# Differential-attention and mLSTM block followed by a gated spatial MLP block

A Trainium2 kernel in Tile, and a series of changes to it. Each change is traced through the code, then its result is given.

Each projection multiplies its activations by one 512-column entry of `UNITS`; `Unit` takes the entries in order, and weights are split into high and low float32r pieces that `need` prefetches through `raw`, `wh` and `wl`. Every projection step (`Unit.mm`) calls `tick`, which runs the functions queued by `later` and, on ticks not marked `quiet` (open ticks), lets `pump` advance the generator at `bg[0]`, so gates, convolution, mLSTM, attention and output transposes are interleaved with the projections. `attention` ends head h at its step 4h + 6, and `head_norm` then takes its remaining parts 2, 5 and 9 ticks later, on `hn` tags with `bufs=2`; `drain` pumps without advancing the tick. Large SBUF tiles share named single-buffer slots such as `B0`, `V1` and `W1`, and a new tenant waits until the old one's last reader is done. All five engines stand under `tc.manual_schedule`, so each keeps the order of the code, and data and slot dependencies order the engines against one another.

## The kernel

This version passes the check below.

~~~python
from concourse import bass as _bass
from concourse import mybir as _my
from concourse.masks import make_identity
F32 = _my.dt.float32
F32R = _my.dt.float32r
BF16 = _my.dt.bfloat16
AF = _my.ActivationFunctionType
ALU = _my.AluOpType
AX = _my.AxisListType
P = 128
T = 512
NT = T // P
D = 1024
ND = D // P
EPS = 1e-6
LAM_INIT = 0.8 - 0.6 * 1.0
NEG = -3.0e38
WARM = 13
WARM2 = 4
WB = 9
ATT = ((4, 4, 5, 5), (5, 5, 6, 6))
MLS = 3
YW, YS = 1, 2
R1, R2, R3 = 4, 5, 4
AHEAD = 7
DA_Q, DA_K, DA_V, DA_Z = 0, 1024, 2048, 3072
ML_QK, ML_V, ML_I, ML_O, ML_Z = 4096, 5120, 6144, 6152, 7176
C_DAG, C_MLG, C_CW, C_CB, C_SG, C_N = 0, 1, 3, 35, 43, 59
def hybrid_kernel(tc, x, pre_g0, w_in0, b_ig, b_fg, conv_w, conv_b, lq1, lk1, lq2, lk2,
                  da_g, ml_g, w_out0, post_g0, pre_g1, w_in1, sg_g, w_sp, b_sp, w_out1,
                  post_g1, out):
    nc = tc.nc
    x = x[0]
    out = out[0]
    PSUM = _bass.MemoryType.PSUM
    from contextlib import ExitStack
    with ExitStack() as ctx:
        big = ctx.enter_context(tc.tile_pool(name="big", bufs=1))
        wk = ctx.enter_context(tc.tile_pool(name="wk", bufs=1))
        ps = ctx.enter_context(tc.tile_pool(name="ps", bufs=1, space=PSUM))
        dr = ctx.enter_context(tc.tile_pool(name="dr", bufs=1, space=_bass.MemoryType.DRAM))
        def slot(tag, name, dtype=F32, shape=(P, 4, 512)):
            return big.tile(list(shape), dtype, name=name, tag=tag)
        def pst(tag, name):
            return ps.tile([P, 512], F32, name=name, tag=tag, bufs=2 if tag == "s" else 1)
        def st(n, name):
            return wk.tile([P, n], F32, name=name, tag=f"st{n}", bufs=6)
        ident = wk.tile([P, P], F32, name="ident")
        make_identity(nc, ident)
        tri = wk.tile([P, P], F32, name="tri")
        nc.gpsimd.memset(tri, 0.0)
        nc.gpsimd.affine_select(out=tri, in_=tri, pattern=[[-1, P]], compare_op=ALU.is_ge,
                                fill=NEG, base=0, channel_multiplier=1)
        ones = wk.tile([P, P], F32, name="ones")
        nc.vector.memset(ones, 1.0)
        mhalf = wk.tile([P, 8], F32, name="mhalf")
        nc.vector.memset(mhalf, -0.5)
        def rstd_of(dst, ssum, n, k):
            nc.vector.tensor_scalar(dst, ssum, 1.0 / n, EPS, ALU.mult, ALU.add)
            nc.gpsimd.tensor_tensor(dst, dst, mhalf[:, :k], ALU.pow)
        xt = {}
        def load_x(i, engs):
            xt[i] = wk.tile([P, 2, 512], F32, name=f"x{i}", tag="p", bufs=2)
            for hf in range(2):
                engs[hf].dma_start(xt[i][:, hf, :],
                                   x[i * P:(i + 1) * P, hf * 512:(hf + 1) * 512])
        rows = wk.tile([P, P], F32, name="rows", tag="sz", bufs=2)
        v8 = lambda a, k: a.rearrange("(k p) -> k p", k=k)
        nc.scalar.preload_act_table(AF.Square)
        xt[0] = wk.tile([P, 2, 512], F32, name="x0", tag="p", bufs=2)
        nc.sync.dma_start(xt[0], x[0:P, :].rearrange("p (h d) -> p h d", h=2))
        gb0 = wk.tile([P, D], F32, name="gb0", tag="pg")
        nc.sync.dma_start(gb0, pre_g0.partition_broadcast(P))
        g0 = [gb0[:, :512], gb0[:, 512:]]
        warm = wk.tile([P, 512], BF16, name="warm", tag="aT", bufs=2)
        nc.vector.memset(warm, 0.0)
        wps = pst("t", "wps")
        def warm_up(n):
            for _ in range(n):
                nc.tensor.matmul(wps, lhsT=warm[:, :P], rhs=warm, start=True, stop=True)
        warm_up(WARM)
        cols = wk.tile([P, C_N], F32, name="cols")
        dag = wk.tile([P, 1], F32, name="dag")
        def load_rows():
            for r, k, a in ((C_DAG, 1, v8(da_g, 1)),
                            (C_MLG, 2, v8(ml_g, 2)),
                            (C_CW, 32, conv_w.rearrange("j (k p) -> (j k) p", k=8)),
                            (C_CB, 8, v8(conv_b, 8)), (C_SG, 16, v8(sg_g, 16))):
                nc.sync.dma_start(rows[r:r + k, :], a)
        def other_cols():
            cps = pst("t", "cps1")
            nc.tensor.transpose(cps[:, :C_N], rows[:C_N, :], ident[:C_N, :C_N])
            nc.vector.tensor_copy(cols, cps[:, :C_N])
            nc.vector.tensor_scalar(dag, cols[:, C_DAG:C_DAG + 1], 1.0 - LAM_INIT, None, ALU.mult)
        def col(i):
            return cols[:, i:i + 1]
        up = lambda n: list(range(n))
        kmap = [g * 4 + b for g in (0, 2, 3, 1) for b in range(4)]
        UNITS = ([(w_in0, c, up(8)) for c in
                  (ML_V, ML_QK + 512, ML_QK, ML_V + 512, DA_V, DA_K, DA_Q, DA_V + 512, ML_O,
                   DA_K + 512, DA_Q + 512, ML_O + 512, DA_Z, ML_Z, ML_Z + 512, DA_Z + 512)]
                 + [(w_out0, c, kmap) for c in (0, 512)]
                 + [(w_in1, 2048 + 512 * j, up(8)) for j in range(4)]
                 + [(w_in1, o + 512 * j, up(8)) for j in range(4) for o in (0, 4096)]
                 + [(w_out1, c, up(16)) for c in (0, 512)])
        STREAM = [(u, n) for u, (_, _, ks) in enumerate(UNITS) for n in range(len(ks))]
        on_pool = set()
        pieces = {}
        state = {"next": 0, "raw": None, "unit": 0}
        def load_raw(u, n):
            w, c0, ks = UNITS[u]
            raw = wk.tile([P, 2, 512], F32, name=f"raw{u}_{n}", tag="raw", bufs=3)
            nc.sync.dma_start(raw, w[ks[n] * P:(ks[n] + 2) * P, c0:c0 + 512]
                              .rearrange("(k p) n -> p k n", p=P))
            state["raw"] = raw
        def split_next():
            if state["next"] >= len(STREAM):
                return
            u, n = STREAM[state["next"]]
            state["next"] += 1
            if n % 2 == 0:
                load_raw(u, n)
            raw = state["raw"]
            wh = wk.tile([P, 512], F32R, name=f"wh{u}_{n}", tag="wh", bufs=WB)
            wl = wk.tile([P, 512], F32R, name=f"wl{u}_{n}", tag="wl", bufs=WB)
            nc.scalar.copy(wh, raw[:, n % 2, :])
            eng = nc.gpsimd if (u, n) in on_pool else nc.vector
            eng.tensor_tensor(wl, raw[:, n % 2, :], wh, ALU.subtract)
            pieces[u, n] = (wh, wl)
        def need(g):
            while state["next"] < min(g, len(STREAM)):
                split_next()
        clock = {"t": 0, "due": [], "next": 0, "quiet": False}
        bg = []
        def later(dt, fn):
            clock["due"].append((clock["t"] + dt, fn))
        def tick():
            clock["t"] += 1
            due = clock["due"]
            clock["due"] = [d for d in due if d[0] > clock["t"]]
            for t, fn in due:
                if t <= clock["t"]:
                    fn()
            if bg and clock["t"] >= clock["next"] and not clock["quiet"]:
                pump()
        class Unit:
            def __init__(self, kind, ah, al):
                self.u = state["unit"]
                state["unit"] += 1
                self.kind, self.ah, self.al = kind, ah, al
                self.ks = UNITS[self.u][2]
                self.base = STREAM.index((self.u, 0))
                self.outs = None
            def mm(self, i, n):
                need(self.base + n + 1)
                if self.outs is None:
                    self.outs = [ps.tile([P, 512], F32, name=f"pj{self.u}_{m}", tag="pj", bufs=4)
                                 for m in range(4)]
                wh, wl = pieces[self.u, n]
                a_h, a_l = self.ah(self.ks[n]), self.al(self.ks[n])
                sl = slice(i * P, (i + 1) * P)
                if self.kind == "nat":
                    ops = ((a_h[:, sl], wh), (a_h[:, sl], wl), (a_l[:, sl], wh))
                else:
                    ops = ((wh[:, sl], a_h), (wh[:, sl], a_l), (wl[:, sl], a_h))
                for m, (a, b) in enumerate(ops):
                    nc.tensor.matmul(self.outs[i], lhsT=a, rhs=b, start=(n == 0 and m == 0),
                                     stop=(n == len(self.ks) - 1 and m == 2))
                tick()
        def project(kind, ah, al, consumer, tail=2, quiet=None):
            un = Unit(kind, ah, al)
            nk = len(un.ks)
            for n in range(0, nk - tail, 2):
                for i in range(4):
                    un.mm(i, n)
                    un.mm(i, n + 1)
                    if i % 2 == 0:
                        need(min(un.base + n + AHEAD + i // 2, un.base + max(n + AHEAD, nk) + 9))
            if quiet is not None:
                for i in range(4):
                    un.mm(i, nk - 2)
                    if i % 2 == 0:
                        need(un.base + nk - 2 + AHEAD + i // 2)
                tail = 1
                clock["quiet"] = True
                nc.scalar.preload_act_table(quiet)
            for i in range(4):
                for n in range(nk - tail, nk):
                    un.mm(i, n)
                    if tail > 2:
                        need(un.base + nk - tail + WB + (n - nk + tail if i == 3 else 0))
                if tail == 2 and i % 2 == 0:
                    need(un.base + nk - 2 + AHEAD + i // 2)
                consumer(i, un.outs[i])
            clock["quiet"] = False
        def norm_transpose(i, xns, hT, lT, hf, nm):
            b = pst("s", f"xnT{i}{hf}_{nm}")
            for k in range(4):
                nc.tensor.transpose(b[:, k * P:(k + 1) * P], xns[:, hf, k * P:(k + 1) * P], ident)
            o_h = hT[hf][:, :, i * P:(i + 1) * P]
            src = b[:].rearrange("p (k t) -> p k t", k=4)
            nc.scalar.copy(o_h, src)
            nc.vector.tensor_tensor(lT[hf][:, :, i * P:(i + 1) * P], src, o_h, ALU.subtract)
        def sumsq(dst, src, n=512):
            junk = wk.tile([P, 1024], BF16, name="junk", tag="junk", bufs=1)
            nc.scalar.activation(junk[:, :n], src, AF.Square, accum_out=dst)
        hT = [slot(f"H{k}", f"hT{k}", F32R) for k in range(2)]
        lT = [slot(f"H{k + 2}", f"lT{k}", F32R) for k in range(2)]
        def stats0(i):
            ss = st(1, f"ss_{i}")
            sumsq(ss, xt[i][:].rearrange("p h d -> p (h d)"), 1024)
            rs = st(1, f"rs{i}_a")
            rstd_of(rs, ss, D, 1)
            return rs
        def scale0(i, rs):
            xn = wk.tile([P, 2, 512], F32, name=f"xn{i}_a", tag="mt", bufs=2)
            for hf in range(2):
                nc.vector.scalar_tensor_tensor(xn[:, hf, :], xt[i][:, hf, :], rs, g0[hf],
                                               ALU.mult, ALU.mult)
            return xn
        ah0 = lambda k: hT[k // 4][:, k % 4, :]
        al0 = lambda k: lT[k // 4][:, k % 4, :]
        def new_mv(p):
            t = slot(f"W{p}", f"mv{p}", F32, (P, 4, 2, 258))
            nc.gpsimd.memset(t[:, :, :, 256:258], 1.0)
            return t
        mv = [new_mv(0)]
        def mlv_consumer(p):
            def f(i, o):
                nc.scalar.copy(mv[p][:, i, :, 0:256], o[:].rearrange("p (h d) -> p h d", h=2))
            return f
        on_pool.update((n // 8, n % 8) for n in (1, 3, 5, 7, 9, 11, 13, 15))
        on_pool.update((18, n) for n in (1, 3, 5, 7))
        un0 = Unit("nat", ah0, al0)
        c0_ = mlv_consumer(0)
        xn = scale0(0, stats0(0))
        norm_transpose(0, xn, hT, lT, 0, 0)
        need(1)
        load_x(1, (nc.sync, nc.sync))
        warm_up(2)
        norm_transpose(0, xn, hT, lT, 1, 0)
        need(4)
        warm_up(WARM2)
        for i in range(NT):
            for n in range(8):
                un0.mm(i, n)
                if i == 0:
                    need(n + 4 if n < 5 else 8)
                else:
                    need(un0.base + 8 + (1 if i < 3 else n - 1))
                if i + 1 < NT:
                    if n == 0:
                        rs = stats0(i + 1)
                    if n == 3:
                        xn = scale0(i + 1, rs)
                        if i + 2 < NT:
                            load_x(i + 2, (nc.sync, nc.sync))
                    if n == 5:
                        norm_transpose(i + 1, xn, hT, lT, 0, 0)
                    if n == 7:
                        norm_transpose(i + 1, xn, hT, lT, 1, 0)
                    if i == 2 and n == 2:
                        load_rows()
            c0_(i, un0.outs[i])
        other_cols()
        N0 = slot("N0", "n0misc", F32, (P, 2048))
        wif = wk.tile([P, 8, 8], F32, name="wif")
        nc.sync.dma_start(wif, w_in0[:, ML_I:ML_I + 8].rearrange("(k p) g -> p k g", p=P))
        bif = wk.tile([P, 8], F32, name="bif")
        nc.sync.dma_start(bif[:, 0:4], b_ig.partition_broadcast(P))
        nc.sync.dma_start(bif[:, 4:8], b_fg.partition_broadcast(P))
        lv = wk.tile([P, 4, 64], F32, name="lv", tag="aT", bufs=2)
        for n, a in enumerate((lq1, lk1, lq2, lk2)):
            nc.sync.dma_start(lv[:, n, :], a.partition_broadcast(P))
        gi = wk.tile([P, 16], F32, name="gi")
        xf = wk.tile([P, 16], F32, name="xf")
        rw = N0[:16, 1100:1100 + 6 * P].rearrange("p (a b) -> p a b", a=6)
        igr, bcum, rr, cm, negM, lenm = (rw[:, a, :] for a in range(6))
        nMb = slot("B0", "nMb")
        mpb = wk.tile([P, 33], F32, name="mpb")
        decay = wk.tile([P, 16], F32, name="decay")
        rcol = wk.tile([P, 16], F32, name="rcol")
        enm = wk.tile([P, 16], F32, name="enm")
        wcol = wk.tile([P, 16], F32, name="wcol")
        lam = wk.tile([P, 1], F32, name="lam")
        def gates():
            wifs = wk.tile([P, 8, 16], F32R, name="wifs")
            nc.scalar.copy(wifs[:, :, 0:8], wif)
            nc.vector.tensor_tensor(wifs[:, :, 8:16], wif, wifs[:, :, 0:8], ALU.subtract)
            fold = wk.tile([16, 8], F32, name="fold")
            nc.vector.tensor_tensor(fold, ident[:16, 0:8], ident[:16, 8:16], ALU.add)
            gT = pst("s", "gT")
            for k in range(8):
                for n, b in enumerate((ah0, al0)):
                    nc.tensor.matmul(gT[:16, :], lhsT=wifs[:, k, :], rhs=b(k),
                                     start=(k == 0 and n == 0), stop=(k == 7 and n == 1))
            grow = N0[:16, 0:512]
            nc.vector.tensor_copy(grow, gT[:16, :])
            yield
            gps = pst("s", "gps")
            for c in range(4):
                nc.tensor.matmul(gps[:, c * 8:c * 8 + 8], lhsT=grow[:, c * P:(c + 1) * P],
                                 rhs=fold, start=True, stop=True)
            gview = gps[:, 0:32].rearrange("p (c g) -> p c g", c=4)
            for dst, o in ((gi, 0), (xf, 4)):
                nc.vector.tensor_tensor(dst[:].rearrange("p (c h) -> p c h", c=4),
                                        gview[:, :, o:o + 4],
                                        bif[:, o:o + 4].unsqueeze(1).to_broadcast([P, 4, 4]),
                                        ALU.add)
            ee = st(16, "ee")
            nc.vector.tensor_scalar(ee, xf, -1.0, None, ALU.mult)
            nc.vector.tensor_tensor(ee, ee, xf, ALU.min)
            nc.scalar.activation(ee, ee, AF.Exp)
            sa = st(16, "sa")
            nc.vector.tensor_scalar(sa, ee, 2.0, None, ALU.add)
            nc.vector.reciprocal(sa, sa)
            nc.vector.tensor_tensor(sa, sa, ee, ALU.mult)
            s2_ = st(16, "s2_")
            nc.vector.tensor_tensor(s2_, sa, sa, ALU.mult)
            acc = st(16, "acc")
            nc.vector.tensor_scalar(acc, s2_, 2.0 / 19, None, ALU.mult)
            for o in (17, 15, 13, 11, 9, 7, 5, 3):
                nc.vector.scalar_tensor_tensor(acc, acc, 2.0 / o, s2_, ALU.add, ALU.mult)
            nc.vector.scalar_tensor_tensor(acc, acc, 2.0, sa, ALU.add, ALU.mult)
            lf = st(16, "lf")
            nc.vector.scalar_tensor_tensor(lf, xf, 0.0, acc, ALU.min, ALU.subtract)
            ldot = st(2, "ldot")
            for n in range(2):
                nc.vector.tensor_tensor(lv[:, 2 * n, :], lv[:, 2 * n, :], lv[:, 2 * n + 1, :],
                                        ALU.mult)
                nc.vector.tensor_reduce(ldot[:, n:n + 1], lv[:, 2 * n, :], axis=AX.X, op=ALU.add)
            nc.scalar.activation(ldot, ldot, AF.Exp)
            nc.vector.tensor_scalar(lam, ldot[:, 0:1], ldot[:, 1:2], LAM_INIT, ALU.subtract, ALU.add)
            yield
            yield
            rps = pst("s", "rps")
            nc.tensor.transpose(rps[:16, 0:P], gi, ident)
            nc.tensor.transpose(rps[:16, P:2 * P], lf, ident)
            nc.vector.tensor_copy(igr, rps[:16, 0:P])
            nc.vector.tensor_copy(cm, rps[:16, P:2 * P])
            nc.vector.tensor_tensor_scan(bcum, ones[:16, :], cm, 0.0, ALU.mult, ALU.add)
            nc.vector.tensor_tensor(rr, igr, bcum, ALU.subtract)
            zrow = wk.tile([16, P], F32, name="zrow")
            nc.vector.memset(zrow, 0.0)
            nc.vector.tensor_tensor_scan(cm, zrow, rr, NEG, ALU.add, ALU.max)
            yield
            cp2 = pst("s", "cp2")
            nc.tensor.transpose(cp2[:1, 0:16], bcum[:, P - 1:P], ident[:16, :16])
            nc.tensor.transpose(cp2[:1, 16:32], cm[:, P - 1:P], ident[:16, :16])
            blR = wk.tile([1, 32], F32, name="blR")
            nc.vector.tensor_copy(blR, cp2[:1, 0:32])
            mrow = wk.tile([1, 32], F32, name="mrow")
            nc.vector.memset(mrow, 0.0)
            for c in range(4):
                nc.vector.tensor_tensor(mrow[:, 16 + 4 * c:20 + 4 * c], mrow[:, 4 * c:4 * c + 4],
                                        blR[:, 16 + 4 * c:20 + 4 * c], ALU.max)
                if c < 3:
                    nc.vector.tensor_tensor(mrow[:, 4 * c + 4:4 * c + 8],
                                            mrow[:, 16 + 4 * c:20 + 4 * c],
                                            blR[:, 4 * c:4 * c + 4], ALU.add)
            yield
            mps = pst("s", "mps")
            nc.tensor.matmul(mps[:, 0:32], lhsT=ones[0:1, :], rhs=mrow, start=True, stop=True)
            nc.tensor.matmul(mps[:16, 32:33], lhsT=mrow[:, 0:16], rhs=ones[0:1, 0:1],
                             start=True, stop=True)
            nc.vector.tensor_copy(mpb[:, 0:32], mps[:, 0:32])
            nc.vector.tensor_copy(mpb[:16, 32:33], mps[:16, 32:33])
            nc.vector.tensor_tensor(decay, mpb[:, 0:16], mpb[:, 16:32], ALU.subtract)
            nc.scalar.activation(decay, decay, AF.Exp)
            nc.vector.tensor_scalar(negM, cm, mpb[:16, 32:33], -1.0, ALU.max, ALU.mult)
            nc.vector.tensor_tensor(lenm, negM, bcum, ALU.subtract)
            scr = dr.tile([16, P], F32, name="scr")
            nc.gpsimd.dma_start(scr, negM)
            nc.gpsimd.dma_start(nMb[:].rearrange("p a b -> p (a b)"),
                                scr[:].rearrange("j l -> (j l)").partition_broadcast(P))
            yield
            tps = pst("s", "tps")
            nc.tensor.transpose(tps[:, 0:16], rr, ident[:16, :16])
            nc.tensor.transpose(tps[:, 16:32], lenm, ident[:16, :16])
            nc.vector.tensor_copy(rcol, tps[:, 0:16])
            nc.scalar.activation(enm, tps[:, 16:32], AF.Exp)
            nc.vector.tensor_tensor(wcol, rcol, mpb[:, 16:32], ALU.subtract)
            nc.scalar.activation(wcol, wcol, AF.Exp)
            yield
        def pump():
            while bg:
                try:
                    clock["next"] = clock["t"] + (next(bg[0]) or 4)
                    break
                except StopIteration:
                    bg.pop(0)
        def drain(g):
            while g in bg:
                pump()
        mq = slot("M0", "mq")
        mk = slot("M1", "mk")
        xp = slot("W1", "xp", F32, (P, 4, 516))
        nc.gpsimd.memset(xp[:, :, 0:3], 0.0)
        def conv_in(i, o):
            nc.scalar.copy(xp[:, i, 3:515], o)
        def conv(dst, blk0, scale):
            for i in range(4):
                b = blk0 + i
                t = wk.tile([P, 512], F32, name=f"cv{b}", tag="tm", bufs=2)
                nc.vector.tensor_scalar(t, xp[:, i, 0:512], col(C_CW + b), None, ALU.mult)
                for j in range(1, 4):
                    nc.vector.scalar_tensor_tensor(t, xp[:, i, j:j + 512], col(C_CW + j * 8 + b), t,
                                                   ALU.mult, ALU.add)
                nc.scalar.activation(dst[:, i, :], t, AF.Silu, bias=col(C_CB + b))
                if scale is not None:
                    nc.gpsimd.tensor_scalar(dst[:, i, :], dst[:, i, :], scale, None, ALU.mult)
                yield
        gg = gates()
        bg.append(gg)
        project("tr", ah0, al0, conv_in)
        drain(gg)
        ck = conv(mk, 4, None)
        bg.append(ck)
        project("tr", ah0, al0, conv_in)
        drain(ck)
        cq = conv(mq, 0, P ** -0.5)
        bg.append(cq)
        mv.append(None)
        def mlv2(i, o):
            if i == 0:
                drain(cq)
                mv[1] = new_mv(1)
            mlv_consumer(1)(i, o)
        project("nat", ah0, al0, mlv2)
        Cst = N0[:, 0:1032].rearrange("p (h d) -> p h d", h=4)
        def ml_a(c, h):
            cs = slice(c * P, (c + 1) * P)
            j = c * 4 + h
            mt = wk.tile([P, 5, P], F32, name=f"mt{j}", tag="mt", bufs=2)
            b = pst("s", f"mS{j}")
            nm = nMb[:, c, h * P:(h + 1) * P]
            nc.tensor.matmul(b[:, 0:P], lhsT=mk[:, h, cs], rhs=mq[:, h, cs], start=True, stop=True)
            if c < 3:
                nc.tensor.transpose(b[:, 2 * P:3 * P], mk[:, h, cs], ident)
            nc.vector.tensor_scalar(mt[:, 0, :], nm, rcol[:, j:j + 1], 0.0,
                                    ALU.add, ALU.min)
            nc.scalar.activation(mt[:, 0, :], mt[:, 0, :], AF.Exp)
            nc.gpsimd.affine_select(out=mt[:, 1, :], in_=mt[:, 0, :], pattern=[[1, P]],
                                    compare_op=ALU.is_ge, fill=0.0, base=0, channel_multiplier=-1)
            if c > 0:
                nc.scalar.activation(mt[:, 2, :], nm, AF.Exp, bias=mpb[:, j:j + 1])
                nc.gpsimd.tensor_tensor(mt[:, 3, :], mt[:, 2, :], mq[:, h, cs], ALU.mult)
            if c < 3:
                nc.scalar.activation(mt[:, 4, :], b[:, 2 * P:3 * P], AF.Copy, scale=wcol[:, j:j + 1])
            return mt, b
        def ml_a2(mt, b):
            nc.vector.tensor_tensor(mt[:, 0, :], b[:, 0:P], mt[:, 1, :], ALU.mult)
        def ml_b(c, h, mt):
            j = c * 4 + h
            va = mv[h // 2][:, c, h % 2, :]
            o = pst("o", f"mN{j}")
            nc.tensor.matmul(o[:, 0:258], lhsT=mt[:, 0, :], rhs=va, start=True, stop=(c == 0))
            if c > 0:
                nc.tensor.matmul(o[:, 0:258], lhsT=mt[:, 3, :], rhs=Cst[:, h, :],
                                 start=False, stop=True)
            if c < 3:
                u = pst("t", f"mU{j}")
                nc.tensor.matmul(u[:, 0:258], lhsT=mt[:, 4, :], rhs=va, start=True, stop=True)
                if c == 0:
                    nc.vector.tensor_copy(Cst[:, h, :], u[:, 0:258])
                else:
                    nc.vector.scalar_tensor_tensor(Cst[:, h, :], Cst[:, h, :], decay[:, j:j + 1],
                                                   u[:, 0:258], ALU.mult, ALU.add)
            dn = st(1, f"dn{j}")
            nc.vector.tensor_scalar(dn, o[:, 256:257], -1.0, enm[:, j:j + 1], ALU.mult, ALU.max)
            nc.vector.tensor_tensor(dn, o[:, 256:257], dn, ALU.max)
            nc.vector.reciprocal(dn, dn)
            nc.vector.tensor_scalar(va[:, 0:256], o[:, 0:256], dn, None, ALU.mult)
        def mlstm():
            items = [(c, h) for c in range(4) for h in range(4)]
            mts = {}
            for n in range(len(items) + 2):
                if 0 <= n - 1 < len(items):
                    ml_a2(*mts[n - 1])
                if n >= 2:
                    ml_b(*items[n - 2], mts.pop(n - 2)[0])
                if n < len(items):
                    mts[n] = ml_a(*items[n])
                yield MLS
        dq, dk, dv = {}, {}, {}
        def copy_consumer(dst, scale=None):
            def f(i, o):
                if scale is None:
                    nc.scalar.copy(dst[:, i, :], o)
                else:
                    nc.scalar.activation(dst[:, i, :], o, AF.Copy, scale=scale)
            return f
        def da_v(p):
            dv[p] = slot(f"V{p}", f"dv{p}")
            project("nat", ah0, al0, copy_consumer(dv[p]))
        LO, HI = slice(0, 64), slice(64, 128)
        def da_k(p, tags):
            def f(i, o):
                if i == 0:
                    if p == 1:
                        drain(ga0)
                    dk[p] = [slot(t, f"{n}{p}", F32R) for t, n in zip(tags, ("ka", "kb", "kl"))]
                ka, kb, kl = dk[p]
                nc.scalar.copy(ka[LO, i, :], o[LO, :])
                nc.scalar.copy(kb[HI, i, :], o[HI, :])
                nc.vector.tensor_tensor(kl[LO, i, :], o[LO, :], ka[LO, i, :], ALU.subtract)
                nc.vector.tensor_tensor(kl[HI, i, :], o[HI, :], kb[HI, i, :], ALU.subtract)
                nc.gpsimd.tensor_copy(ka[HI, i, :], ka[LO, i, :])
                nc.gpsimd.tensor_copy(kb[LO, i, :], kb[HI, i, :])
            project("tr", ah0, al0, f)
        def da_q(p, tags):
            qa, qb = (slot(t, f"{n}{p}", F32R) for t, n in zip(tags, ("qa", "qb")))
            dq[p] = (qa, qb)
            def f(i, o):
                nc.scalar.activation(qa[LO, i, :], o[LO, :], AF.Copy, scale=0.125)
                nc.scalar.activation(qb[HI, i, :], o[HI, :], AF.Copy, scale=0.125)
                nc.vector.scalar_tensor_tensor(qa[HI, i, :], o[LO, :], 0.125, qa[LO, i, :],
                                               ALU.mult, ALU.subtract)
                nc.vector.scalar_tensor_tensor(qb[LO, i, :], o[HI, :], 0.125, qb[HI, i, :],
                                               ALU.mult, ALU.subtract)
            project("tr", ah0, al0, f)
        def att_a(p, h, i):
            nk = (i + 1) * P
            nm = f"{p}{h}{i}"
            sm = st(4, f"sm{nm}")
            nmx = st(2, f"nm{nm}")
            pr = wk.tile([P, 2, 512], F32, name=f"p{nm}", tag="p", bufs=2)
            n2 = max(nk, 256)
            for c in range(2):
                cc = (LO, HI)[c]
                s = pst("s", f"sc{nm}{c}")
                qs = dq[p][c][:, h, i * P:(i + 1) * P]
                nc.tensor.matmul(s[:, :n2], lhsT=qs, rhs=dk[p][c][:, h, 0:n2],
                                 start=True, stop=False)
                nc.tensor.matmul(s[:, :n2], lhsT=qs[cc, :], rhs=dk[p][2][cc, h, 0:n2],
                                 start=False, stop=True)
                nc.vector.tensor_tensor(s[:, i * P:nk], s[:, i * P:nk], tri, ALU.add)
                nc.vector.reduce_max(nmx[:, c:c + 1], s[:, :nk], axis=AX.X, negate=True)
                nc.scalar.activation(pr[:, c, :nk], s[:, :nk], AF.Exp, bias=nmx[:, c:c + 1],
                                     accum_out=sm[:, c:c + 1])
            return pr, sm, nk
        def att_a2(pr, sm, nk):
            nc.vector.reciprocal(sm[:, 2:4], sm[:, 0:2])
            nc.vector.tensor_tensor(sm[:, 3:4], sm[:, 3:4], lam, ALU.mult)
            nc.vector.tensor_scalar(pr[:, 1, :nk], pr[:, 1, :nk], sm[:, 3:4], None, ALU.mult)
            nc.vector.scalar_tensor_tensor(pr[:, 0, :nk], pr[:, 0, :nk], sm[:, 2:3], pr[:, 1, :nk],
                                           ALU.mult, ALU.subtract)
        def att_b(p, h, i, pr):
            nk = (i + 1) * P
            nm = f"{p}{h}{i}"
            tp = pst("t", f"at{nm}")
            for kb in range(i + 1):
                nc.tensor.transpose(tp[:, kb * P:(kb + 1) * P], pr[:, 0, kb * P:(kb + 1) * P], ident)
            aT = wk.tile([P, 512], F32, name=f"aT{nm}", tag="aT", bufs=2)
            nc.scalar.copy(aT[:, :nk], tp[:, :nk])
            return aT
        ao = {}
        def att_c(p, h, i, aT):
            if i == 3:
                ao[p, h] = pst("o", f"ao{p}{h}")
            o = ao[p, h]
            for kb in range(i + 1):
                nc.tensor.matmul(o[:, i * P:(i + 1) * P], lhsT=aT[:, kb * P:(kb + 1) * P],
                                 rhs=dv[p][:, kb, h * P:(h + 1) * P],
                                 start=(kb == 0), stop=(kb == i))
        def head_norm(p, h):
            o = ao.pop((p, h))
            od = dv[p][:, :, h * P:(h + 1) * P]
            nc.scalar.copy(od, o[:].rearrange("p (i d) -> p i d", i=4))
            yield
            am = st(4, f"am{p}{h}")
            nc.vector.tensor_reduce(am, od, axis=AX.X, op=ALU.max, apply_absolute_value=True)
            b, nb, f, lim, g1, g2, ss = (wk.tile([P, 4], F32, name=f"{n}{p}{h}", tag="hn" + n, bufs=2)
                                         for n in "bnflgks")
            gp = nc.gpsimd
            gp.tensor_scalar(b, am, 2.0 ** 60, None, ALU.is_le)
            gp.tensor_scalar(f, b, 2.0 ** -70, None, ALU.max)
            gp.tensor_scalar(lim, b, 3.0e38, 2.0 ** -12, ALU.mult, ALU.max)
            gp.tensor_scalar(nb, am, 2.0 ** 60, None, ALU.is_gt)
            gp.tensor_scalar(g2, nb, 2.0 ** 33, 1.0, ALU.mult, ALU.max)
            gp.tensor_scalar(g1, nb, 2.0 ** 100, 2.0 ** -7, ALU.mult, ALU.max)
            yield
            for i in range(4):
                junk = wk.tile([P, 1024], BF16, name="junk", tag="junk", bufs=1)
                nc.scalar.activation(junk[:, :P], od[:, i, :], AF.Square, scale=f[:, i:i + 1],
                                     accum_out=ss[:, i:i + 1])
            yield
            nc.vector.tensor_tensor(nb, ss, lim, ALU.is_le)
            nc.vector.tensor_tensor(ss, ss, lim, ALU.min)
            gp.tensor_tensor(ss, ss, g1, ALU.mult)
            gp.tensor_tensor(ss, ss, g2, ALU.mult)
            gp.tensor_scalar(ss, ss, EPS, None, ALU.add)
            gp.tensor_tensor(ss, ss, mhalf[:, :4], ALU.pow)
            gp.tensor_tensor(ss, ss, nb, ALU.mult)
            gp.tensor_tensor(od, od, ss[:].unsqueeze(2).to_broadcast([P, 4, P]), ALU.mult)
            yield
        def attention(p):
            items = [(h, i) for h in range(4) for i in (3, 2, 1, 0)]
            pr, aT, todo = {}, {}, set()
            def second(n):
                if n in todo:
                    todo.remove(n)
                    att_a2(*pr[n])
            for n in range(len(items) + 3):
                if 0 <= n - 3 < len(items):
                    att_c(p, *items[n - 3], aT.pop(n - 3))
                    if items[n - 3][1] == 0:
                        g = head_norm(p, items[n - 3][0])
                        next(g)
                        later(2, lambda g=g: next(g))
                        later(5, lambda g=g: next(g))
                        later(9, lambda g=g: next(g))
                if 0 <= n - 2 < len(items):
                    second(n - 2)
                    aT[n - 2] = att_b(p, *items[n - 2], pr.pop(n - 2)[0])
                if n < len(items):
                    pr[n] = att_a(p, *items[n])
                    todo.add(n)
                    later(3, lambda n=n: second(n))
                yield ATT[p][items[n][1]] if n < len(items) else 4
        yh, yl = {}, {}
        def transpose_y(e, srcs, g, dst_h, dst_l):
            b = pst("t", f"yT{e}")
            for i in range(4):
                nc.tensor.transpose(b[:, i * P:(i + 1) * P], srcs[i], ident)
            nc.scalar.activation(dst_h, b, AF.Copy, scale=g)
            nc.vector.scalar_tensor_tensor(dst_l, b, g, dst_h, ALU.mult, ALU.subtract)
        def da_z(p, slots):
            def f(i, o):
                sz = wk.tile([P, 512], F32, name=f"dz{p}{i}", tag="sz", bufs=2)
                nc.scalar.activation(sz, o, AF.Silu)
                nc.vector.tensor_tensor(dv[p][:, i, :], dv[p][:, i, :], sz, ALU.mult)
            project("nat", ah0, al0, f, quiet=AF.Silu)
            def g():
                yield YW
                yh[p] = slot(slots[0], f"yh{p}", F32R)
                yl[p] = slot(slots[1], f"yl{p}", F32R)
                for b in range(4):
                    transpose_y(4 * p + b, [dv[p][:, i, b * P:(b + 1) * P] for i in range(4)], dag,
                                yh[p][:, b, :], yl[p][:, b, :])
                    yield YS
            return g()
        mrs = {}
        def ml_o(p):
            ss = wk.tile([P, 4, 2], F32, name=f"mss{p}")
            def f(i, o):
                sz = wk.tile([P, 512], F32, name=f"mo{p}{i}", tag="sz", bufs=2)
                nc.scalar.activation(sz, o, AF.Sigmoid)
                nc.vector.tensor_tensor(mv[p][:, i, :, 0:256], mv[p][:, i, :, 0:256],
                                        sz[:].rearrange("p (h d) -> p h d", h=2), ALU.mult)
                def squares():
                    for h in range(2):
                        sumsq(ss[:, i, h:h + 1], mv[p][:, i, h, 0:256], 256)
                    if i == 3:
                        s8 = ss[:].rearrange("p i h -> p (i h)")
                        rstd_of(s8, s8, 256, 8)
                later(8, squares)
            project("nat", ah0, al0, f, quiet=AF.Sigmoid)
            mrs[p] = ss
        def ml_z(p, slots):
            def f(i, o):
                sz = wk.tile([P, 512], F32, name=f"mz{p}{i}", tag="sz", bufs=2)
                nc.scalar.activation(sz, o, AF.Silu)
                for h in range(2):
                    v = mv[p][:, i, h, 0:256]
                    nc.vector.scalar_tensor_tensor(v, v, mrs[p][:, i, h:h + 1],
                                                   sz[:, h * 256:(h + 1) * 256], ALU.mult, ALU.mult)
            project("nat", ah0, al0, f, quiet=AF.Silu)
            def g():
                yield YW
                yh[2 + p] = slot(slots[0], f"yh{2 + p}", F32R)
                yl[2 + p] = slot(slots[1], f"yl{2 + p}", F32R)
                for b in range(4):
                    h, q = b // 2, b % 2
                    transpose_y(8 + 4 * p + b,
                                [mv[p][:, i, h, q * P:(q + 1) * P] for i in range(4)],
                                col(C_MLG + q), yh[2 + p][:, b, :], yl[2 + p][:, b, :])
                    yield YS
            return g()
        gm = mlstm()
        bg.append(gm)
        da_v(0)
        da_k(0, ("A0", "A1", "B1"))
        drain(gm)
        da_q(0, ("B0", "N0"))
        ga0 = attention(0)
        bg.append(ga0)
        da_v(1)
        ml_o(0)
        da_k(1, ("M0", "M1", "B1"))
        da_q(1, ("B0", "N0"))
        ga1 = attention(1)
        bg.append(ga1)
        ml_o(1)
        bg.append(da_z(0, ("A0", "A1")))
        bg.append(ml_z(0, ("M0", "M1")))
        bg.append(ml_z(1, ("V0", "W0")))
        drain(ga1)
        bg.append(da_z(1, ("B0", "B1")))
        def out_project(layer, ah, al, post_g, h1, done, y0tag):
            gb = wk.tile([P, D], F32, name=f"pg{layer}", tag="pg")
            nc.gpsimd.dma_start(gb, post_g.partition_broadcast(P))
            y0 = slot(y0tag, f"y0_{layer}")
            sp = wk.tile([P, 4, 2], F32, name=f"sp{layer}")
            def f0(i, o):
                sumsq(sp[:, i, 0:1], o)
                nc.vector.tensor_scalar(sp[:, i, 0:1], sp[:, i, 0:1], 1.0 / D, EPS, ALU.mult, ALU.add)
                nc.vector.tensor_tensor(y0[:, i, :], o, gb[:, 0:512], ALU.mult)
            def f1(i, o):
                sumsq(sp[:, i, 1:2], o)
                y1 = wk.tile([P, 2, 512], F32, name=f"pt{layer}{i}", tag="p", bufs=2)
                nc.vector.tensor_tensor(y1[:, 1, :], o, gb[:, 512:1024], ALU.mult)
                rs = st(1, f"pr{layer}{i}")
                nc.vector.tensor_scalar(rs, sp[:, i, 1:2], 1.0 / D, sp[:, i, 0:1], ALU.mult, ALU.add)
                nc.gpsimd.tensor_tensor(rs, rs, mhalf[:, :1], ALU.pow)
                def residual():
                    for hf, src in ((0, y0[:, i, :]), (1, y1[:, 1, :])):
                        hsl = h1(i, hf)
                        nc.vector.scalar_tensor_tensor(hsl, src, rs, hsl, ALU.mult, ALU.add)
                        if layer == 1:
                            nc.sync.dma_start(out[i * P:(i + 1) * P, hf * 512:(hf + 1) * 512], hsl)
                    done(i)
                if layer == 1 and i == 3:
                    residual()
                else:
                    later(R1, residual)
            project("nat", ah, al, f0)
            project("nat", ah, al, f1, tail=8)
        h1t = []
        def h1(i, hf):
            return h1t[i // 2][:, 2 * (i % 2) + hf, :]
        def load_h1():
            for t, n in (("W1", "h1a"), ("V1", "h1b")):
                h1t.append(slot(t, n))
                for i in range(2):
                    r0 = (2 * len(h1t) - 2 + i) * P
                    nc.gpsimd.dma_start(h1t[-1][:, 2 * i:2 * i + 2, :],
                                        x[r0:r0 + P, :].rearrange("p (h d) -> p h d", h=2))
            yield
        bg.append(load_h1())
        hT1 = [slot(f"H{k}", f"hT1{k}", F32R) for k in range(2)]
        lT1 = [slot(f"H{k + 2}", f"lT1{k}", F32R) for k in range(2)]
        g1 = []
        for hf in range(2):
            g1.append(wk.tile([P, 512], F32, name=f"g1{hf}", tag="aT", bufs=2))
            nc.gpsimd.dma_start(g1[hf], pre_g1[hf * 512:(hf + 1) * 512].partition_broadcast(P))
        def next_norm(i):
            ss = st(1, f"ts_{i}")
            sumsq(ss, h1t[i // 2][:, 2 * (i % 2):2 * (i % 2) + 2, :].rearrange("p h d -> p (h d)"), 1024)
            rs = st(1, f"rs{i}_b")
            rstd_of(rs, ss, D, 1)
            def f():
                xn = wk.tile([P, 2, 512], F32, name=f"xn{i}_b", tag="mt", bufs=2)
                for hf in range(2):
                    nc.vector.scalar_tensor_tensor(xn[:, hf, :], h1(i, hf), rs, g1[hf],
                                                   ALU.mult, ALU.mult)
                later(R3, lambda: norm_transpose(i, xn, hT1, lT1, 0, 1))
                later(R3 + 1, lambda: norm_transpose(i, xn, hT1, lT1, 1, 1))
            later(R2, f)
        out_project(0, lambda k: yh[k // 4][:, k % 4, :], lambda k: yl[k // 4][:, k % 4, :],
                    post_g0, h1, next_norm, "N0")
        ah1 = lambda k: hT1[k // 4][:, k % 4, :]
        al1 = lambda k: lT1[k // 4][:, k % 4, :]
        sv = wk.tile([P, 4, 4], F32, name="sv")
        v1 = []
        for j in range(4):
            vt = slot(("A0", "A1", "M0", "M1")[j], f"v1_{j}")
            v1.append(vt)
            def fv(i, o, vt=vt, j=j):
                nc.scalar.activation(vt[:, i, :], o, AF.Gelu_apprx_tanh)
                sumsq(sv[:, i, j:j + 1], vt[:, i, :])
            if j > 0:
                project("nat", ah1, al1, fv)
                continue
            un = Unit("nat", ah1, al1)
            for i in range(NT):
                for k in range(8):
                    un.mm(i, k)
                    need(un.base + 9 + (k if i == 3 else 0))
                fv(i, un.outs[i])
        wmT = wk.tile([P, 8, P], F32, name="wmT", tag="mt", bufs=2)
        bsp = wk.tile([P, 8, P], F32, name="bsp", tag="mt", bufs=2)
        nc.gpsimd.dma_start(bsp[:].rearrange("p g t -> p (g t)"),
                            b_sp.rearrange("g t -> (g t)").partition_broadcast(P))
        def spatial_weights(q):
            wr = wk.tile([P, 4, P], F32, name=f"wr{q}", tag="aT", bufs=2)
            nc.gpsimd.dma_start(wr, w_sp[4 * q:4 * q + 4].rearrange("g t s -> t g s"))
            def turn():
                b = pst("t", f"wT{q}")
                for g in range(4):
                    nc.tensor.transpose(b[:, g * P:(g + 1) * P], wr[:, g, :], ident)
                half = wmT[:, 4 * q:4 * q + 4, :]
                nc.vector.tensor_copy(half, b[:].rearrange("p (g t) -> p g t", g=4))
                nc.gpsimd.affine_select(out=half, in_=half, pattern=[[0, 4], [1, P]],
                                        compare_op=ALU.is_ge, fill=0.0, base=0,
                                        channel_multiplier=-1)
            later(24 + 4 * q, turn)
        spatial_weights(0)
        spatial_weights(1)
        rv = wk.tile([P, 4], F32, name="rv")
        nc.vector.tensor_reduce(rv, sv, axis=AX.X, op=ALU.add)
        rstd_of(rv, rv, 2048, 4)
        for j in range(4):
            for i in range(4):
                nc.vector.tensor_scalar(v1[j][:, i, :], v1[j][:, i, :], rv[:, i:i + 1], None, ALU.mult)
        y1h, y1l = [], []
        for j in range(4):
            gus = []
            def fu(i, o, j=j, gus=gus):
                if i % 2 == 0:
                    gus.append(wk.tile([P, 2, 512], F32, name=f"gu{j}{i}", tag="p", bufs=2))
                nc.scalar.activation(gus[-1][:, i % 2, :], o, AF.Gelu_apprx_tanh)
            project("tr", ah1, al1, fu)
            tg = (("B0", "B1"), ("V0", "W0"), ("N0", "A0"), ("A1", "M0"))[j]
            y1h.append(slot(tg[0], f"y1h{j}", F32R))
            y1l.append(slot(tg[1], f"y1l{j}", F32R))
            def fz(i, o, j=j, gus=gus):
                sz = wk.tile([P, 512], F32, name=f"sz{j}{i}", tag="sz", bufs=2)
                nc.scalar.activation(sz, o, AF.Silu)
                nc.gpsimd.tensor_tensor(sz, gus[i // 2][:, i % 2, :], sz, ALU.mult)
                s = pst("s", f"vs{j}{i}")
                g = 2 * j + i // 2
                for c in range(4):
                    nc.tensor.matmul(s[:, c * P:(c + 1) * P], lhsT=v1[j][:, c, i * P:(i + 1) * P],
                                     rhs=wmT[:, g, :], start=True, stop=True)
                t = wk.tile([P, 512], F32, name=f"vt{j}{i}", tag="tm", bufs=2)
                nc.vector.scalar_tensor_tensor(
                    t[:].rearrange("p (c t) -> p c t", c=4), s[:].rearrange("p (c t) -> p c t", c=4),
                    col(C_SG + 4 * j + i), bsp[:, g, :].unsqueeze(1).to_broadcast([P, 4, P]),
                    ALU.mult, ALU.add)
                nc.vector.tensor_tensor(t, t, sz, ALU.mult)
                nc.scalar.copy(y1h[j][:, i, :], t)
                nc.vector.tensor_tensor(y1l[j][:, i, :], t, y1h[j][:, i, :], ALU.subtract)
            project("tr", ah1, al1, fz)
        out_project(1, lambda k: y1h[k // 4][:, k % 4, :], lambda k: y1l[k // 4][:, k % 4, :],
                    post_g1, h1, lambda i: None, "M1")
_INS = ['x', 'l0_pre_g', 'l0_w_in', 'l0_b_igate', 'l0_b_fgate', 'l0_conv_w', 'l0_conv_b',
        'l0_lambda_q1', 'l0_lambda_k1', 'l0_lambda_q2', 'l0_lambda_k2', 'l0_da_head_g',
        'l0_ml_head_g', 'l0_w_out', 'l0_post_g', 'l1_pre_g', 'l1_w_in', 'l1_sg_norm_g',
        'l1_w_spatial', 'l1_b_spatial', 'l1_w_out', 'l1_post_g']
_OUTS = [((1, 512, 1024), 'float32')]
def kernel(**inputs):
    import numpy as _np
    import concourse.bacc as _bacc
    import concourse.tile as _tile
    from concourse import mybir as _mybir
    from concourse.bass_utils import run_bass_kernel_spmd as _run
    nc = _bacc.Bacc("TRN2", target_bir_lowering=False, num_devices=1)
    arrays, args = {}, []
    for name in _INS:
        a = _np.ascontiguousarray(inputs[name])
        arrays[f"in_{name}_dram"] = a
        args.append(nc.dram_tensor(f"in_{name}_dram", a.shape, _mybir.dt.from_np(a.dtype), kind="ExternalInput").ap())
    for i, (shape, dtype) in enumerate(_OUTS):
        dt = _mybir.dt.from_np(_np.dtype(dtype))
        args.append(nc.dram_tensor(f"out_{i}_dram", shape, dt, kind="ExternalOutput").ap())
    with _tile.TileContext(nc) as tc:
        with tc.manual_schedule(engines={_mybir.EngineType.PE, _mybir.EngineType.Activation,
                                        _mybir.EngineType.DVE, _mybir.EngineType.Pool,
                                        _mybir.EngineType.SP}):
            hybrid_kernel(tc, *args)
    r = _run(nc, [arrays], core_ids=[0])
    got = tuple(r.results[0][f"out_{i}_dram"] for i in range(len(_OUTS)))
    return got[0]
~~~

## The check

Each version is built for the chip and then run in the instruction-level simulator with its race detector on. The run must end, and the outputs must be finite and agree with the reference within bounds. A version can fail by a data race (a PSUM bank conflict among them), a semaphore race, a deadlock, NaN or inf, wrong values, a read of memory that it has not written, or a refusal by the build. The simulator fills memory that was never written with NaN and refuses most reads of bytes that still belong to an earlier tile. Tile gives a tile its slot at its first write; tiles of one tag take their slots in the order in which the code first writes them, while other ready work may be reordered; a deadlock over slots is found when the kernel is built.

## Change 1, to the kernel above

~~~diff
--- before.py
+++ after.py
@@ -18,9 +18,7 @@
 WARM = 13
 WARM2 = 4
 WB = 9
-ATT = ((4, 4, 5, 5), (5, 5, 6, 6))
-MLS = 3
-YW, YS = 1, 2
+ATT = (4, 4, 5, 5)
 R1, R2, R3 = 4, 5, 4
 AHEAD = 7
 DA_Q, DA_K, DA_V, DA_Z = 0, 1024, 2048, 3072
@@ -97,7 +95,7 @@
         up = lambda n: list(range(n))
         kmap = [g * 4 + b for g in (0, 2, 3, 1) for b in range(4)]
         UNITS = ([(w_in0, c, up(8)) for c in
-                  (ML_V, ML_QK + 512, ML_QK, ML_V + 512, DA_V, DA_K, DA_Q, DA_V + 512, ML_O,
+                  (ML_V, ML_QK + 512, ML_QK, ML_V + 512, DA_V, DA_V + 512, DA_K, DA_Q, ML_O,
                    DA_K + 512, DA_Q + 512, ML_O + 512, DA_Z, ML_Z, ML_Z + 512, DA_Z + 512)]
                  + [(w_out0, c, kmap) for c in (0, 512)]
                  + [(w_in1, 2048 + 512 * j, up(8)) for j in range(4)]
@@ -176,13 +174,8 @@
                     un.mm(i, n + 1)
                     if i % 2 == 0:
                         need(min(un.base + n + AHEAD + i // 2, un.base + max(n + AHEAD, nk) + 9))
+            clock["quiet"] = quiet is not None
             if quiet is not None:
-                for i in range(4):
-                    un.mm(i, nk - 2)
-                    if i % 2 == 0:
-                        need(un.base + nk - 2 + AHEAD + i // 2)
-                tail = 1
-                clock["quiet"] = True
                 nc.scalar.preload_act_table(quiet)
             for i in range(4):
                 for n in range(nk - tail, nk):
@@ -481,7 +474,7 @@
                     ml_b(*items[n - 2], mts.pop(n - 2)[0])
                 if n < len(items):
                     mts[n] = ml_a(*items[n])
-                yield MLS
+                yield
         dq, dk, dv = {}, {}, {}
         def copy_consumer(dst, scale=None):
             def f(i, o):
@@ -617,7 +610,7 @@
                     pr[n] = att_a(p, *items[n])
                     todo.add(n)
                     later(3, lambda n=n: second(n))
-                yield ATT[p][items[n][1]] if n < len(items) else 4
+                yield ATT[items[n][1]] if n < len(items) else 4
         yh, yl = {}, {}
         def transpose_y(e, srcs, g, dst_h, dst_l):
             b = pst("t", f"yT{e}")
@@ -631,14 +624,14 @@
                 nc.scalar.activation(sz, o, AF.Silu)
                 nc.vector.tensor_tensor(dv[p][:, i, :], dv[p][:, i, :], sz, ALU.mult)
             project("nat", ah0, al0, f, quiet=AF.Silu)
+            yh[p] = slot(slots[0], f"yh{p}", F32R)
+            yl[p] = slot(slots[1], f"yl{p}", F32R)
             def g():
-                yield YW
-                yh[p] = slot(slots[0], f"yh{p}", F32R)
-                yl[p] = slot(slots[1], f"yl{p}", F32R)
+                yield 6
                 for b in range(4):
                     transpose_y(4 * p + b, [dv[p][:, i, b * P:(b + 1) * P] for i in range(4)], dag,
                                 yh[p][:, b, :], yl[p][:, b, :])
-                    yield YS
+                    yield
             return g()
         mrs = {}
         def ml_o(p):
@@ -666,37 +659,38 @@
                     nc.vector.scalar_tensor_tensor(v, v, mrs[p][:, i, h:h + 1],
                                                    sz[:, h * 256:(h + 1) * 256], ALU.mult, ALU.mult)
             project("nat", ah0, al0, f, quiet=AF.Silu)
+            yh[2 + p] = slot(slots[0], f"yh{2 + p}", F32R)
+            yl[2 + p] = slot(slots[1], f"yl{2 + p}", F32R)
             def g():
-                yield YW
-                yh[2 + p] = slot(slots[0], f"yh{2 + p}", F32R)
-                yl[2 + p] = slot(slots[1], f"yl{2 + p}", F32R)
+                yield 6
                 for b in range(4):
                     h, q = b // 2, b % 2
                     transpose_y(8 + 4 * p + b,
                                 [mv[p][:, i, h, q * P:(q + 1) * P] for i in range(4)],
                                 col(C_MLG + q), yh[2 + p][:, b, :], yl[2 + p][:, b, :])
-                    yield YS
+                    yield
             return g()
         gm = mlstm()
         bg.append(gm)
         da_v(0)
-        da_k(0, ("A0", "A1", "B1"))
+        da_v(1)
         drain(gm)
-        da_q(0, ("B0", "N0"))
+        da_k(0, ("A0", "A1", "B0"))
+        da_q(0, ("B1", "N0"))
         ga0 = attention(0)
         bg.append(ga0)
-        da_v(1)
         ml_o(0)
-        da_k(1, ("M0", "M1", "B1"))
-        da_q(1, ("B0", "N0"))
+        da_k(1, ("M0", "M1", "B0"))
+        da_q(1, ("B1", "N0"))
         ga1 = attention(1)
         bg.append(ga1)
         ml_o(1)
-        bg.append(da_z(0, ("A0", "A1")))
-        bg.append(ml_z(0, ("M0", "M1")))
-        bg.append(ml_z(1, ("V0", "W0")))
+        bg.insert(0, da_z(0, ("A0", "A1")))
         drain(ga1)
-        bg.append(da_z(1, ("B0", "B1")))
+        bg.insert(0, ml_z(0, ("M0", "M1")))
+        bg.insert(0, ml_z(1, ("V0", "W0")))
+        gz = da_z(1, ("B0", "B1"))
+        bg.append(gz)
         def out_project(layer, ah, al, post_g, h1, done, y0tag):
             gb = wk.tile([P, D], F32, name=f"pg{layer}", tag="pg")
             nc.gpsimd.dma_start(gb, post_g.partition_broadcast(P))
@@ -726,18 +720,12 @@
                     later(R1, residual)
             project("nat", ah, al, f0)
             project("nat", ah, al, f1, tail=8)
-        h1t = []
+        h1t = [slot("W1", "h1a"), slot("V1", "h1b")]
         def h1(i, hf):
             return h1t[i // 2][:, 2 * (i % 2) + hf, :]
-        def load_h1():
-            for t, n in (("W1", "h1a"), ("V1", "h1b")):
-                h1t.append(slot(t, n))
-                for i in range(2):
-                    r0 = (2 * len(h1t) - 2 + i) * P
-                    nc.gpsimd.dma_start(h1t[-1][:, 2 * i:2 * i + 2, :],
-                                        x[r0:r0 + P, :].rearrange("p (h d) -> p h d", h=2))
-            yield
-        bg.append(load_h1())
+        for i in range(NT):
+            nc.gpsimd.dma_start(h1t[i // 2][:, 2 * (i % 2):2 * (i % 2) + 2, :],
+                                x[i * P:(i + 1) * P, :].rearrange("p (h d) -> p h d", h=2))
         hT1 = [slot(f"H{k}", f"hT1{k}", F32R) for k in range(2)]
         lT1 = [slot(f"H{k + 2}", f"lT1{k}", F32R) for k in range(2)]
         g1 = []
~~~

The change reorders the differential-attention projections and `UNITS`, reassigns `B0` and `B1`, simplifies pump spacing and the quiet tail, inserts the output transposes other than `gz` at the front of `bg`, and loads `h1t` directly. Two things are to be checked: whether every `project` call consumes its own `UNITS` entry, and whether the `h1t` loads into `W1` and `V1` can wait for `gz`'s later reads of `dv[1]` without deadlock.

From entry 4 `UNITS` reads `DA_V, DA_V + 512, DA_K, DA_Q, ML_O`, then `DA_K + 512, DA_Q + 512, ML_O + 512, DA_Z, ML_Z, ML_Z + 512, DA_Z + 512`. The calls run `da_v(0)`, `da_v(1)`, `da_k(0)`, `da_q(0)`, `ml_o(0)`, `da_k(1)`, `da_q(1)`, `ml_o(1)`, `da_z(0)`, `ml_z(0)`, `ml_z(1)`, `da_z(1)`: entries 4 to 15, one for one.

Pool waits at the `h1b` loads until `gz` has read `dv[1]`. `gz` yields 6 first, so its blocks come at ticks 7, 11, 15 and 19 of unit 16. No engine needs later Pool work before that: unit 16 is not in `on_pool`, and `gb` is read only after tick 56. The blocks finish and `V1` is released. `W1` was last read during `da_z(1)`.

`attention(1)` runs steps 0 to 11 in the 24 open ticks each of `ml_o(1)` and `da_z(0)`. `drain(ga1)` therefore ends only heads 2 and 3 at one tick, which `bufs=2` holds. `attention(0)` likewise has run steps 0 to 11 when `da_k(1)` drains it at tick 26, and head 1's last part, due at tick 28, is queued ahead of the parts of heads 2 and 3.

Verdict: it passes the check.

Result: the version passed the check.

## Change 2, on top of change 1

~~~diff
--- before.py
+++ after.py
@@ -685,12 +685,11 @@
         ga1 = attention(1)
         bg.append(ga1)
         ml_o(1)
-        bg.insert(0, da_z(0, ("A0", "A1")))
+        bg.append(da_z(0, ("A0", "A1")))
+        bg.append(ml_z(0, ("M0", "M1")))
+        bg.append(ml_z(1, ("V0", "W0")))
         drain(ga1)
-        bg.insert(0, ml_z(0, ("M0", "M1")))
-        bg.insert(0, ml_z(1, ("V0", "W0")))
-        gz = da_z(1, ("B0", "B1"))
-        bg.append(gz)
+        bg.append(da_z(1, ("B0", "B1")))
         def out_project(layer, ah, al, post_g, h1, done, y0tag):
             gb = wk.tile([P, D], F32, name=f"pg{layer}", tag="pg")
             nc.gpsimd.dma_start(gb, post_g.partition_broadcast(P))
@@ -720,12 +719,18 @@
                     later(R1, residual)
             project("nat", ah, al, f0)
             project("nat", ah, al, f1, tail=8)
-        h1t = [slot("W1", "h1a"), slot("V1", "h1b")]
+        h1t = []
         def h1(i, hf):
             return h1t[i // 2][:, 2 * (i % 2) + hf, :]
-        for i in range(NT):
-            nc.gpsimd.dma_start(h1t[i // 2][:, 2 * (i % 2):2 * (i % 2) + 2, :],
-                                x[i * P:(i + 1) * P, :].rearrange("p (h d) -> p h d", h=2))
+        def load_h1():
+            for t, n in (("W1", "h1a"), ("V1", "h1b")):
+                h1t.append(slot(t, n))
+                for i in range(2):
+                    r0 = (2 * len(h1t) - 2 + i) * P
+                    nc.gpsimd.dma_start(h1t[-1][:, 2 * i:2 * i + 2, :],
+                                        x[r0:r0 + P, :].rearrange("p (h d) -> p h d", h=2))
+            yield
+        bg.append(load_h1())
         hT1 = [slot(f"H{k}", f"hT1{k}", F32R) for k in range(2)]
         lT1 = [slot(f"H{k + 2}", f"lT1{k}", F32R) for k in range(2)]
         g1 = []
~~~

The change appends the `da_z` and `ml_z` generators to `bg` in call order instead of inserting them in front, and moves the `h1t` loads into a generator, `load_h1`, queued last. Two things are to be checked: whether every `yh` and `yl` block is written before `out_project` reads it, and whether `load_h1` runs before the first `residual` uses `h1`.

`pump` advances only `bg[0]`, and entries 12 to 15 give 24 open ticks each. The queue order is `ga1`, `da_z(0)`, `ml_z(0)`, `ml_z(1)`, `da_z(1)`, `load_h1`. `ga1` takes its last step at tick 1 of `ml_z(1)`'s projection; `da_z(0)`'s blocks follow at ticks 11 to 23, and `ml_z(0)`'s at ticks 7 to 19 of `da_z(1)`'s projection. In unit 16 `ml_z(1)`'s blocks fall at ticks 1 to 13 and `da_z(1)`'s at 23 to 35. `kmap` takes groups 0, 2, 3, 1 at eight ticks per pair of blocks, so `yh[3]` is first read after tick 32 and `yh[1]` after tick 48. Every block is written first.

`load_h1` follows at tick 39 of unit 16, after the last reads of `mv[1]` and `dv[1]`. `f1` belongs to unit 17 with `tail=8`: 32 ticks, eight more for `i` = 0, then `later(R1, residual)` with `R1` = 4. Both `h1t` tiles are in the list by then, and each residual depends on its load.

Verdict: it passes the check.

Result: the version passed the check.

## Change 3, on top of change 1

~~~diff
--- before.py
+++ after.py
@@ -18,7 +18,9 @@
 WARM = 13
 WARM2 = 4
 WB = 9
-ATT = (4, 4, 5, 5)
+ATT = ((4, 4, 5, 5), (5, 5, 6, 6))
+MLS = 3
+YW, YS = 1, 2
 R1, R2, R3 = 4, 5, 4
 AHEAD = 7
 DA_Q, DA_K, DA_V, DA_Z = 0, 1024, 2048, 3072
@@ -95,7 +97,7 @@
         up = lambda n: list(range(n))
         kmap = [g * 4 + b for g in (0, 2, 3, 1) for b in range(4)]
         UNITS = ([(w_in0, c, up(8)) for c in
-                  (ML_V, ML_QK + 512, ML_QK, ML_V + 512, DA_V, DA_V + 512, DA_K, DA_Q, ML_O,
+                  (ML_V, ML_QK + 512, ML_QK, ML_V + 512, DA_V, DA_K, DA_Q, DA_V + 512, ML_O,
                    DA_K + 512, DA_Q + 512, ML_O + 512, DA_Z, ML_Z, ML_Z + 512, DA_Z + 512)]
                  + [(w_out0, c, kmap) for c in (0, 512)]
                  + [(w_in1, 2048 + 512 * j, up(8)) for j in range(4)]
@@ -610,7 +612,7 @@
                     pr[n] = att_a(p, *items[n])
                     todo.add(n)
                     later(3, lambda n=n: second(n))
-                yield ATT[items[n][1]] if n < len(items) else 4
+                yield ATT[p][items[n][1]] if n < len(items) else 4
         yh, yl = {}, {}
         def transpose_y(e, srcs, g, dst_h, dst_l):
             b = pst("t", f"yT{e}")
@@ -631,7 +633,7 @@
                 for b in range(4):
                     transpose_y(4 * p + b, [dv[p][:, i, b * P:(b + 1) * P] for i in range(4)], dag,
                                 yh[p][:, b, :], yl[p][:, b, :])
-                    yield
+                    yield YS
             return g()
         mrs = {}
         def ml_o(p):
@@ -659,16 +661,16 @@
                     nc.vector.scalar_tensor_tensor(v, v, mrs[p][:, i, h:h + 1],
                                                    sz[:, h * 256:(h + 1) * 256], ALU.mult, ALU.mult)
             project("nat", ah0, al0, f, quiet=AF.Silu)
-            yh[2 + p] = slot(slots[0], f"yh{2 + p}", F32R)
-            yl[2 + p] = slot(slots[1], f"yl{2 + p}", F32R)
             def g():
-                yield 6
+                yield YW
+                yh[2 + p] = slot(slots[0], f"yh{2 + p}", F32R)
+                yl[2 + p] = slot(slots[1], f"yl{2 + p}", F32R)
                 for b in range(4):
                     h, q = b // 2, b % 2
                     transpose_y(8 + 4 * p + b,
                                 [mv[p][:, i, h, q * P:(q + 1) * P] for i in range(4)],
                                 col(C_MLG + q), yh[2 + p][:, b, :], yl[2 + p][:, b, :])
-                    yield
+                    yield YS
             return g()
         gm = mlstm()
         bg.append(gm)
~~~

The change reorders the `DA_V`, `DA_K` and `DA_Q` entries of `UNITS`, gives `attention` per-pass spacing, applies `YW` and `YS` to generator yields, and allocates `ml_z`'s outputs inside its generator. Two things are to be checked: whether the order of `project` calls matches the order of `UNITS`, and whether `ml_z(1)` writes `V0` and `W0` only after the last reads of `dv[0]` and `mv[0]`.

From entry 4 `UNITS` reads `DA_V, DA_K, DA_Q, DA_V + 512`, but the calls run `da_v(0)`, `da_v(1)`, `da_k(0)`, `da_q(0)`: `da_v(1)` takes `DA_K` columns. The build, which settles slots, precedes those wrong values. `drain(ga1)` pumps `da_z(0)`'s generator, and `ml_z(1)`'s projection `ml_z(0)`'s, so `dv[0]` and `mv[0]` are read before `ml_z(1)`'s starts.

`attention(1)` yields 6, 6, 5, 5 per head. The 24 open ticks each of `ml_o(1)` and `da_z(0)` carry steps 0 to 9; `drain(ga1)` runs steps 10 to 18 without a tick. Heads 1, 2 and 3 end together, so their `head_norm` parts meet at ticks 2, 5 and 9 of `ml_z(0)`, on `bufs=2`.

Pool stops at head 3's `lim`: both `hnl` slots await DVE's tick 9 reads. Activation stops at head 3's squares: both `hns` slots await Pool's tick 9 work, behind `lim`. Unit 13's piece 7, split after tick 6, puts its `wh` copy behind those squares, and DVE's `wl` awaits it ahead of the tick 9 reads. The circle is closed.

Verdict: it deadlocks.

Result: the version deadlocked.

~~~text
DeadlockException: Deadlock detected!
Tile raw14_4_4043 (needed by I-4044, InstDMACopy from kernel.py::113) is waiting for a slot of tag 'raw' of pool 'wk' (bufs=3); all of that tag's slots are held by raw13_6_3892, raw14_0_3974, raw14_2_4008.
Tile l13_3882 (needed by I-3888, InstTensorScalarPtr from kernel.py::573) is waiting for a slot of tag 'hnl' of pool 'wk' (bufs=2); all of that tag's slots are held by l11_3852, l12_3867.
Tile s13_3885 (needed by I-3924, InstActivation from kernel.py::580) is waiting for a slot of tag 'hns' of pool 'wk' (bufs=2); all of that tag's slots are held by s11_3855, s12_3870.
If the tiles on a line above must be live at the same time, raise bufs= for their tag or give some of them another tag.
  line 847, in kernel: with _tile.TileContext(nc) as tc:
~~~

## Change 4, on top of change 1

~~~diff
--- before.py
+++ after.py
@@ -426,17 +426,18 @@
             j = c * 4 + h
             mt = wk.tile([P, 5, P], F32, name=f"mt{j}", tag="mt", bufs=2)
             b = pst("s", f"mS{j}")
-            nm = nMb[:, c, h * P:(h + 1) * P]
+            nc.tensor.matmul(b[:, P:2 * P], lhsT=ident[:16, j:j + 1].to_broadcast([16, P]),
+                             rhs=negM, start=True, stop=True)
             nc.tensor.matmul(b[:, 0:P], lhsT=mk[:, h, cs], rhs=mq[:, h, cs], start=True, stop=True)
             if c < 3:
                 nc.tensor.transpose(b[:, 2 * P:3 * P], mk[:, h, cs], ident)
-            nc.vector.tensor_scalar(mt[:, 0, :], nm, rcol[:, j:j + 1], 0.0,
+            nc.vector.tensor_scalar(mt[:, 0, :], b[:, P:2 * P], rcol[:, j:j + 1], 0.0,
                                     ALU.add, ALU.min)
             nc.scalar.activation(mt[:, 0, :], mt[:, 0, :], AF.Exp)
             nc.gpsimd.affine_select(out=mt[:, 1, :], in_=mt[:, 0, :], pattern=[[1, P]],
                                     compare_op=ALU.is_ge, fill=0.0, base=0, channel_multiplier=-1)
             if c > 0:
-                nc.scalar.activation(mt[:, 2, :], nm, AF.Exp, bias=mpb[:, j:j + 1])
+                nc.scalar.activation(mt[:, 2, :], b[:, P:2 * P], AF.Exp, bias=mpb[:, j:j + 1])
                 nc.gpsimd.tensor_tensor(mt[:, 3, :], mt[:, 2, :], mq[:, h, cs], ALU.mult)
             if c < 3:
                 nc.scalar.activation(mt[:, 4, :], b[:, 2 * P:3 * P], AF.Copy, scale=wcol[:, j:j + 1])
~~~

The change makes `ml_a` build its broadcast row of `negM` by a matmul with a broadcast `ident` column into `b[:, P:2 * P]`, in place of reading `nMb`. Two things are to be checked: whether that matmul puts row `c * 4 + h` of a still intact `negM` on all partitions, and whether the three results sharing bank `b` leave one another intact until read.

The stationary operand `ident[:16, j:j + 1].to_broadcast([16, P])` is column `j` of the identity, 16 rows, repeated 128 times. Every output partition so receives the sum over k of `ident[k, j]` times `negM[k, :]`, which is row `j = c * 4 + h`. `gates` wrote `negM` in that row order at columns 1612 to 1739 of `N0`, and `drain(gg)` came earlier. Of `N0`, `mlstm` writes only `Cst`, columns 0 to 1031, and the next tenant of `N0` follows `drain(gm)`. The rows are intact.

`b` is one bank of 512 fp32 columns; the results take 0–127, 128–255 and 256–383. Each is one complete matmul or transpose. The Trainium skill's page "PSUM — Partial Sum Buffer" states that a starting matmul clears bits over the bank, while bytes it does not write keep their data. Nothing accumulates into `b` afterwards, so all three survive. `ml_a2` reads columns 0–127 one step later, ahead of that step's `ml_a`, so the two slots of tag `s` suffice.

Verdict: it passes the check.

Result: the version passed the check.

## Change 5, to the kernel above

~~~diff
--- before.py
+++ after.py
@@ -692,11 +692,12 @@
         ga1 = attention(1)
         bg.append(ga1)
         ml_o(1)
-        bg.append(da_z(0, ("A0", "A1")))
-        bg.append(ml_z(0, ("M0", "M1")))
-        bg.append(ml_z(1, ("V0", "W0")))
+        bg.insert(0, da_z(0, ("A0", "A1")))
         drain(ga1)
-        bg.append(da_z(1, ("B0", "B1")))
+        bg.insert(0, ml_z(0, ("M0", "M1")))
+        bg.insert(0, ml_z(1, ("V0", "W0")))
+        gz = da_z(1, ("B0", "B1"))
+        bg.append(gz)
         def out_project(layer, ah, al, post_g, h1, done, y0tag):
             gb = wk.tile([P, D], F32, name=f"pg{layer}", tag="pg")
             nc.gpsimd.dma_start(gb, post_g.partition_broadcast(P))
@@ -726,18 +727,12 @@
                     later(R1, residual)
             project("nat", ah, al, f0)
             project("nat", ah, al, f1, tail=8)
-        h1t = []
+        h1t = [slot("W1", "h1a"), slot("V1", "h1b")]
         def h1(i, hf):
             return h1t[i // 2][:, 2 * (i % 2) + hf, :]
-        def load_h1():
-            for t, n in (("W1", "h1a"), ("V1", "h1b")):
-                h1t.append(slot(t, n))
-                for i in range(2):
-                    r0 = (2 * len(h1t) - 2 + i) * P
-                    nc.gpsimd.dma_start(h1t[-1][:, 2 * i:2 * i + 2, :],
-                                        x[r0:r0 + P, :].rearrange("p (h d) -> p h d", h=2))
-            yield
-        bg.append(load_h1())
+        for i in range(NT):
+            nc.gpsimd.dma_start(h1t[i // 2][:, 2 * (i % 2):2 * (i % 2) + 2, :],
+                                x[i * P:(i + 1) * P, :].rearrange("p (h d) -> p h d", h=2))
         hT1 = [slot(f"H{k}", f"hT1{k}", F32R) for k in range(2)]
         lT1 = [slot(f"H{k + 2}", f"lT1{k}", F32R) for k in range(2)]
         g1 = []
~~~

The change inserts the `da_z(0)` and `ml_z` generators at the front of `bg`, and replaces `load_h1` by immediate allocation and loading of `h1t`. Two things are to be checked: whether the `h1b` load into `V1` can wait for `gz`'s later reads of `dv[1]` without deadlock, and whether `ml_z(0)`'s generator has read all of `mv[0]` before `ml_z(1)`'s writes `W0`.

Pool waits at the `h1b` loads until `gz` has read `dv[1]`, by tick 8 of unit 16. No engine needs later Pool work before that: unit 16 is not in `on_pool`, and `gb` is read only after tick 56. `ml_z(0)`'s blocks fall at ticks 2 to 8 of `ml_z(1)`'s projection, before `ml_z(1)`'s generator exists, so `W0` is free.

`ml_o(1)` and `da_z(0)` leave 28 open ticks each; at spacings 6, 6, 5, 5 `attention(1)` has run steps 0 to 9. `drain(ga1)` runs steps 10 to 18 without a tick, so heads 1, 2 and 3 take their `head_norm` parts together at ticks 2, 5 and 9 of `ml_z(0)`, on `bufs=2`.

Pool stops at head 3's `lim`: both `hnl` slots await DVE's tick 9 reads. Activation stops at head 3's squares: both `hns` slots await Pool's tick 9 work, behind `lim`. Unit 13's piece 7, split after tick 6, puts its `wh` copy behind those squares, and DVE's `wl` awaits it ahead of the tick 9 reads. The circle is closed.

Verdict: it deadlocks.

Result: the version deadlocked.

~~~text
DeadlockException: Deadlock detected!
Tile raw14_4_4039 (needed by I-4040, InstDMACopy from kernel.py::113) is waiting for a slot of tag 'raw' of pool 'wk' (bufs=3); all of that tag's slots are held by raw13_6_3892, raw14_0_3974, raw14_2_4008.
Tile l13_3882 (needed by I-3888, InstTensorScalarPtr from kernel.py::578) is waiting for a slot of tag 'hnl' of pool 'wk' (bufs=2); all of that tag's slots are held by l11_3852, l12_3867.
Tile s13_3885 (needed by I-3924, InstActivation from kernel.py::585) is waiting for a slot of tag 'hns' of pool 'wk' (bufs=2); all of that tag's slots are held by s11_3855, s12_3870.
If the tiles on a line above must be live at the same time, raise bufs= for their tag or give some of them another tag.
  line 852, in kernel: with _tile.TileContext(nc) as tc:
~~~
